# A change to a kernel

A Trainium2 kernel in Tile. Each change is traced through the code before it is run; then its result is given, and at the end why.

## The inputs

From the reference program:

~~~python
D_MODEL = 1024
BATCH = 1
SEQ = 512
DEPTH = 1
PLE_DIM = 256
CHUNK = 128
A_GROUPS = 8
A_GROUP_DIM = D_MODEL // A_GROUPS
A_WIDTH = A_GROUPS * A_GROUP_DIM
B_HEADS = 8
B_QK_DIM = 64
B_V_DIM = 2 * B_QK_DIM
B_QK_WIDTH = B_HEADS * 2 * B_QK_DIM
B_WIDTH = B_HEADS * B_V_DIM
Q_BLOCK = 128
ROPE_THETA = 10000.0
LN_EPS = 1e-5
RMS_EPS = 1e-5
DEEPNORM_ALPHA = (2 * DEPTH) ** 0.25
DEEPNORM_BETA = (8 * DEPTH) ** -0.25
IN_SIZES = (A_WIDTH, A_WIDTH, A_WIDTH, B_QK_WIDTH, B_QK_WIDTH, B_WIDTH, B_WIDTH, D_MODEL, D_MODEL)
IN_WIDTH = sum(IN_SIZES)
IN_OFFSETS = tuple(int(o) for o in np.cumsum(IN_SIZES)[:-1])
B_V_OFFSET = 3 * A_WIDTH + 2 * B_QK_WIDTH
kernel_name = "hybrid_gmlp_diffattn_gated_deepnorm"
_drawn_inputs = setup_inputs
def setup_inputs(seed: int = 0) -> dict:
    key = jax.random.key(seed)
    ks = jax.random.split(key, 24)
    f32 = jnp.float32
    nrm = lambda k, shape, scale: jax.random.normal(k, shape, f32) * scale
    x = nrm(ks[0], (BATCH, SEQ, D_MODEL), 1.0)
    p = nrm(ks[1], (DEPTH, BATCH, SEQ, PLE_DIM), 1.0)
    offset = jax.random.randint(ks[2], (BATCH, 1), 0, 1024, dtype=jnp.int32)
    positions = offset + jnp.arange(SEQ, dtype=jnp.int32)[None, :]
    w_in = nrm(ks[3], (DEPTH, D_MODEL, IN_WIDTH), D_MODEL ** -0.5)
    w_in = w_in.at[:, :, B_V_OFFSET:B_V_OFFSET + B_WIDTH].multiply(DEEPNORM_BETA)
    a_ln_g = 1.0 + nrm(ks[4], (DEPTH, A_WIDTH), 0.05)
    a_ln_b = nrm(ks[5], (DEPTH, A_WIDTH), 0.02)
    a_w_s = nrm(ks[6], (DEPTH, A_GROUPS, CHUNK, CHUNK), CHUNK ** -0.5)
    a_b_s = 1.0 + nrm(ks[7], (DEPTH, A_GROUPS, CHUNK), 0.1)
    b_lam_q1 = nrm(ks[8], (DEPTH, B_QK_DIM), 0.1)
    b_lam_k1 = nrm(ks[9], (DEPTH, B_QK_DIM), 0.1)
    b_lam_q2 = nrm(ks[10], (DEPTH, B_QK_DIM), 0.1)
    b_lam_k2 = nrm(ks[11], (DEPTH, B_QK_DIM), 0.1)
    b_subln_g = 1.0 + nrm(ks[12], (DEPTH, B_V_DIM), 0.05)
    w_branch_a = nrm(ks[13], (DEPTH, A_WIDTH, D_MODEL), A_WIDTH ** -0.5 * DEEPNORM_BETA)
    w_branch_b = nrm(ks[14], (DEPTH, B_WIDTH, D_MODEL), B_WIDTH ** -0.5 * DEEPNORM_BETA)
    w_out = nrm(ks[15], (DEPTH, D_MODEL, D_MODEL), D_MODEL ** -0.5 * DEEPNORM_BETA)
    w_ple = nrm(ks[16], (DEPTH, PLE_DIM, D_MODEL), PLE_DIM ** -0.5 * DEEPNORM_BETA)
    w_ple_gate = nrm(ks[17], (DEPTH, D_MODEL, D_MODEL), D_MODEL ** -0.5)
    ln_g = 1.0 + nrm(ks[18], (DEPTH, D_MODEL), 0.05)
    ln_b = nrm(ks[19], (DEPTH, D_MODEL), 0.02)
    return {"x": x, "p": p, "positions": positions, "w_in": w_in,
            "a_ln_g": a_ln_g, "a_ln_b": a_ln_b, "a_w_s": a_w_s, "a_b_s": a_b_s,
            "b_lam_q1": b_lam_q1, "b_lam_k1": b_lam_k1, "b_lam_q2": b_lam_q2, "b_lam_k2": b_lam_k2,
            "b_subln_g": b_subln_g, "w_branch_a": w_branch_a, "w_branch_b": w_branch_b,
            "w_out": w_out, "w_ple": w_ple, "w_ple_gate": w_ple_gate,
            "ln_g": ln_g, "ln_b": ln_b}
def setup_inputs(seed=0):
    import zlib
    import numpy as np
    out = dict(_drawn_inputs(seed))
    spreads = {}
    factors = {'a_ln_g': 36.242,
     'a_ln_b': 64.0,
     'a_b_s': 8.0,
     'b_lam_q1': 7.441,
     'b_lam_k1': 24.402,
     'b_lam_q2': 38.399,
     'b_lam_k2': 12.436,
     'b_subln_g': 21.502,
     'ln_b': 2.847}
    for name, (base, spread) in spreads.items():
        noise = np.random.default_rng([zlib.crc32(name.encode()), seed]).standard_normal(out[name].shape)
        drawn = base * np.exp(spread * noise) if base else spread * noise
        out[name] = __import__('jax').numpy.asarray(drawn.astype(out[name].dtype))
    for name, factor in factors.items():
        out[name] = (out[name] * factor).astype(out[name].dtype)
    return out
~~~

## The kernel

This version passes the check below. Parts that the changes do not touch are left out, as marked.

~~~python
import heapq
import math
from contextlib import ExitStack
import numpy as np
import concourse.bass as bass
import concourse.tile as tile
from concourse import mybir
from concourse._compat import with_exitstack
from concourse.masks import make_identity
F32 = mybir.dt.float32
F32R = mybir.dt.float32r
BF16 = mybir.dt.bfloat16
I32 = mybir.dt.int32
AF = mybir.ActivationFunctionType
OP = mybir.AluOpType
AX = mybir.AxisListType
P = 128
D = 1024
T = 512
KT = D // P
NT = T // P
NH = 8
DK = 64
HALF = DK // 2
PLE = 256
ALPHA = 2.0 ** 0.25
LAM_INIT = 0.2
EPS = 1e-5
BIG = 1e30
WARM = 9
GATE = 6
ASK = 14
# ... lines 33 to 39 stand in the diff
COMBINE = (10, 10, 13, 11)
TURN = (23, 24, 32, 27)
VALUES = (34, 36, 41, 41)
TAIL = (2, 14, 26, 44)
# ... lines 44 to 62 stand in the diff
RESIDUE = (30, 18)
def two_pi_parts():
    rest, parts = 2.0 * math.pi, []
    for bits in (5, 1, 7, 7):
        e = math.floor(math.log2(rest)) - bits + 1
        q = math.floor(rest / 2.0 ** e) * 2.0 ** e
        parts.append(q)
        rest -= q
    parts.append(float(np.float32(rest)))
    return parts
def feature_units(off, n):
    return [("f", [off + g * P + c for c in range(P)]) for g in range(n)]
# ... lines 75 to 86 stand in the diff
UA, VA, ZA, QO, KO, VO, ZB, GA, GB = (i * D for i in range(9))
QUARTERS = {"11": (0, 1), "21": (2, 3), "12": (4, 5), "22": (6, 7)}
CHAINS = (("a", "11"), ("c", "21"), ("a", "12"), ("b", "22"), ("a", "22"), ("b", "12"), ("a", "21"))
READY = ("11", "21", 0, "22", 1, 2, 3)
MAKING = ((0, "begin", "11"), (2, "begin", "22"), (0, "add", "12"), (2, "add", "12"),
          (1, "begin", 0), (1, "add", "22"), (3, "begin", 1), (3, "add", "21"))
def plan():
    units, steps, made_of = [], [], {}
    def add(name, w, us):
        for u in us:
            steps.append((name, len(units), "", None))
            units.append((w, u))
    def quad(name, w, us):
        first, last = len(units), {}
        units.extend((w, u) for u in us)
        for chain, quarter in CHAINS:
            for j in range(2):
                steps.append((name, first + QUARTERS[quarter][j], chain, last.get((chain, j))))
                last[chain, j] = len(steps) - 1
    def ready_quad(name, w, us):
        first = len(units)
        units.extend((w, u) for u in us)
        for what in READY:
            for j in range(2):
                unit = ("sum", what, j) if isinstance(what, int) else first + QUARTERS[what][j]
                steps.append((name, unit, "xy"[j], None))
        for q, us in QUARTERS.items():
            made_of[q] = [first + u for u in us]
# ... lines 115 to 126 stand in the diff
    quad("gb", "in", token_units(GB))
    quad("pg", "pg", token_units(0))
    add("ple", "ple", [("p", 1), ("p", 0)])
    ready_quad("wb", "b", token_units(0))
    add("wa", "a", token_units(0))
    add("out", "out", token_units(0))
    return units, steps, made_of
UNITS, STEPS, MADE_OF = plan()
FOLLOWS = {step[3]: i for i, step in enumerate(STEPS) if step[3] is not None}
def pack(ws):
    out = np.empty((len(UNITS), P, 1024), np.float32)
    for i, (w, u) in enumerate(UNITS):
        a = ws[w]
        if u[0] == "f":
            cols = u[1]
            if cols[-1] - cols[0] == P - 1:
                s = a[:, cols[0]:cols[0] + P]
            else:
                s = a[:, cols]
            out[i] = s.reshape(KT, P, P).transpose(1, 0, 2).reshape(P, 1024)
# ... lines 147 to 155 left out
def bcast(ap, n, parts=P):
    return bass.AP(tensor=ap.tensor, offset=ap.offset, ap=[[0, parts], [1, n]])
@with_exitstack
def hybrid_layer(ctx: ExitStack, tc: tile.TileContext, a, out: bass.AP):
    nc = tc.nc
    pe, dve, act, pool, sp = nc.tensor, nc.vector, nc.scalar, nc.gpsimd, nc.sync
    ctx.enter_context(tc.manual_schedule())
    consts = ctx.enter_context(tc.tile_pool(name="consts", bufs=1))
    wraw = ctx.enter_context(tc.tile_pool(name="wraw", bufs=3))
    wsp = ctx.enter_context(tc.tile_pool(name="wsp", bufs=4))
    big = ctx.enter_context(tc.tile_pool(name="big", bufs=1))
    psum = ctx.enter_context(tc.tile_pool(name="psum", bufs=1, space=bass.MemoryType.PSUM))
    dram = ctx.enter_context(tc.tile_pool(name="dram", bufs=1, space=bass.MemoryType.DRAM))
    def pbank(tag, bufs):
        return psum.tile([P, T], F32, tag=tag, name=f"ps_{tag}", bufs=bufs)
    def pp():
        return pbank("pp", 3)
    def main_banks():
        return [pp(), pp(), pp(), pbank("tx", 1)]
# ... lines 175 to 178 left out
    def later(n, fn, *args):
        clock[1] += 1
        heapq.heappush(agenda, (clock[0] + n, clock[1], fn, args))
# ... lines 182 to 191 left out
    def three(ps, s_h, s_l, m_h, m_l, first, last, read_within=False):
        product(ps, s_h, m_h, first, False, read_within)
# ... lines 194 to 198 left out
    def cut(h, l, x, alone=False):
        if alone:
            dve.tensor_copy(h, x)
        else:
            act.activation(h, x, AF.Copy)
        dve.tensor_tensor(out=l, in0=x, in1=h.bitcast(F32), op=OP.subtract)
    sums = []
    wsd = dram.tile([4, 2, P, 1024], F32, name="wsd")
    def weights(unit):
        return W[unit] if isinstance(unit, int) else wsd[unit[1], unit[2]]
    def make_sums(at):
        def step(n, what, of, j):
            source = weights(("sum", of, j) if isinstance(of, int) else MADE_OF[of][j])
            if what == "add":
                pool.dma_start(out=wsd[n, j], in_=source, accum_op=OP.add, max_dma_last_dim=4096)
            else:
                sp.dma_start(out=wsd[n, j], in_=source)
        for i, (n, what, of) in enumerate(MAKING):
            for j in range(2):
                later(at[i] + 12 * j, step, n, what, of, j)
    def load(u, pieces=1, first=sp):
# ... lines 220 to 228 left out
        n = 1024 // pieces
        raw[u] = r
        for j in range(pieces):
            queue = sp if j else first
            queue.dma_start(out=r[:, j * n:(j + 1) * n], in_=weights(unit)[:, j * n:(j + 1) * n])
            yield
    def follow(u):
        if u in FOLLOWS:
            raw[FOLLOWS[u]] = raw[u]
            pool.dma_start(out=raw[u], in_=W[STEPS[FOLLOWS[u]][1]], accum_op=OP.add)
# ... lines 239 to 243 left out
    def prep(u, pieces=1):
        if u < len(STEPS) and u not in split:
            run(load(u))
            h, l = parts_of(u)
            n = 1024 // pieces
            for j in range(pieces):
# ... lines 250 to 253 left out
    def spread(u, high=HIGH[0], low=LOW[0]):
# ... lines 255 to 257 left out
        def high_part():
            act.activation(h, raw[u], AF.Copy)
        def low_part():
            dve.tensor_tensor(out=l, in0=raw[u], in1=h.bitcast(F32), op=OP.subtract)
# ... lines 262 to 264 left out
    def next_unit(name):
# ... lines 266 to 273 left out
        return split.pop(u)
    def next_pair(name, i):
# ... lines 276 to 282 left out
        def ask(at, v, fits=lambda chain: True):
            if v < len(STEPS) and fits(STEPS[v][2]):
                later(at, lambda: run(load(v)))
        for v in range(u + 4, u + 8):
            ask(1, v, lambda chain: chain in ("x", "y"))
        within = [bool(v < len(STEPS) and STEPS[v][2]) for v in range(u, u + 6)]
        ask(1 if within[2] else 20, u + 6)
        ask(9, u + 5, lambda chain: chain != "b" and chain != "c")
        ask(12, u + 7, lambda chain: chain != "a" and (chain or within[4]))
        for j, at in enumerate(SPLITS.get(name, SPLITS[""])):
            spread(u + 2 + j, *(BEHIND if i == 5 and j and name != "wb" else at))
        return split.pop(u), split.pop(u + 1)
# ... lines 295 to 297 left out
    def feature_group(ps, name, mh, ml):
        h, l = next_unit(name)
        for k in range(KT):
            s = slice(k * P, (k + 1) * P)
            three(ps, h[:, s], l[:, s], mh[:, k, :], ml[:, k, :], k == 0, k == KT - 1)
    def token_chunk(banks, name, sh, sl):
        for k in range(KT):
# ... lines 305 to 307 left out
            for t in range(NT):
                ts = slice(t * P, (t + 1) * P)
                three(banks[t], sh[:, k, ts], sl[:, k, ts], h[:, m], l[:, m], k == 0, k == KT - 1)
    zeros = big.tile([P, T], BF16, name="zeros", tag="Y")
# ... lines 312 to 315 left out
    xh = big.tile([P, KT, T], F32R, name="xh", tag="X0")
    xl = big.tile([P, KT, T], F32R, name="xl", tag="X1")
    xr = big.tile([P, KT, T], F32, name="xr", tag="U")
    arrive = [load(u, 2, sp if u else act) for u in range(3)]
    next(arrive[0])
    for k in range(KT):
        sp.dma_start(out=xr[:, k, :], in_=a["xT"][k * P:(k + 1) * P, :])
# ... lines 323 to 328 left out
    pool.affine_select(out=mask[:, T - P:], in_=mask[:, T - P:], compare_op=OP.is_ge, fill=-BIG,
                       base=0, pattern=[[-1, P]], channel_multiplier=1)
# ... lines 331 to 338 left out
    lamv = consts.tile([P, 4, DK], F32, name="lamv")
    def load_constants():
        sp.dma_start(out=g08, in_=a["subln_g"].rearrange("a p -> p a"))
        for i, n in enumerate(("q1", "k1", "q2", "k2")):
            sp.dma_start(out=lamv[:, i, :], in_=bcast(a["lam_" + n], DK))
    attn = ExitStack()
    ap_ = attn.enter_context(tc.tile_pool(name="attn", bufs=1))
    v = ap_.tile([P, NT, D], F32, name="v")
    def small(shape, name, bufs=6):
        return consts.tile(shape, F32, name=name, tag=name, bufs=bufs)
    def rope_tables():
        pos = ap_.tile([P, P], I32, name="pos", tag="m", bufs=6)
        ang = ap_.tile([P, P], F32, name="ang", tag="m", bufs=6)
        n = ap_.tile([P, P], F32, name="nn", tag="m", bufs=6)
        made = [ap_.tile([P, P], F32, name="made", tag="m", bufs=6) for _ in range(2)]
        spread_out = dram.tile([2, P, P], F32, name="tables")
        magic = 1.5 * 2.0 ** 23
        near = float(np.float32(2 * math.pi))
        def ask_positions():
            pool.dma_start(out=invf, in_=a["invf"])
            for c in range(NT):
                pool.dma_start(out=pos[c * HALF:(c + 1) * HALF, :],
                             in_=bcast(a["pos"][:, c * P:(c + 1) * P], P, HALF))
# ... lines 362 to 364 left out
        def reduce(parts):
            dve.tensor_scalar(out=n, in0=ang, scalar1=1.0 / (2 * math.pi), scalar2=magic,
                              op0=OP.mult, op1=OP.add)
            dve.tensor_scalar(out=n, in0=n, scalar1=magic, scalar2=None, op0=OP.subtract)
            for c in parts:
                dve.scalar_tensor_tensor(out=ang, in0=n, scalar=-c, in1=ang, op0=OP.mult, op1=OP.add)
        def sines():
            pi32 = float(np.float32(math.pi))
            dve.tensor_scalar(out=ang, in0=ang, scalar1=pi32, scalar2=-pi32, op0=OP.min, op1=OP.max)
            dve.scalar_tensor_tensor(out=n, in0=ang, scalar=-1.0, in1=ang, op0=OP.mult, op1=OP.max)
            act.activation(made[0], ang, AF.Sin)
            act.activation(made[1], n, AF.Sin, bias=halfpi[:, 0:1], scale=-1.0)
        def put():
            for i, t in enumerate(made):
                act.dma_start(out=spread_out[i], in_=t)
# ... lines 380 to 386 stand in the diff
        angles()
        reduce(two_pi_parts())
        yield
        reduce((near, float(np.float32(2 * math.pi - near))))
        sines()
        later(TABLES[0], put)
        later(TABLES[1], get)
        yield
    tables = rope_tables()
    next(tables)
    cuts = [prep(u, 2) for u in range(3)]
    for k in range(KT):
        cut(xh[:, k, :], xl[:, k, :], xr[:, k, :], k == 0)
# ... lines 400 to 406 left out
    def lam_dots():
        junk = small([P, DK], "junk", 1)
        for i in range(2):
            dve.tensor_tensor(out=junk, in0=lamv[:, 2 * i, :], in1=lamv[:, 2 * i + 1, :], op=OP.mult)
            dve.tensor_reduce(out=lamd[:, i:i + 1], in_=junk, axis=AX.X, op=OP.add)
# ... lines 412 to 414 left out
    def lam():
        dve.tensor_tensor(out=neglam, in0=lame[:, 1:2], in1=lame[:, 0:1], op=OP.subtract)
        dve.tensor_scalar(out=neglam, in0=neglam, scalar1=-LAM_INIT, scalar2=None, op0=OP.add)
    tmp = []
    def pairs(turn):
        one, two = [pp(), pp()], [pp(), pbank("tx", 1)]
        return (one, two)[not turn], (one, two)[turn], [pbank("sc", 2) for _ in range(2)]
    def of_parts(h, l, k0, t0):
        def at(t, k):
            ts = slice(t0 + t * P, t0 + (t + 1) * P)
            return h[:, k0 + k, ts], l[:, k0 + k, ts]
        return at
    def of_sum(parts, c):
        def at(t, k):
            ts = slice(t * P, (t + 1) * P)
            return parts[0][:, c, k, ts], parts[1][:, c, k, ts]
        return at
    def operands(h, l, parts):
        s1, s2, n4, s3 = parts if callable(parts[0]) else [of_sum(parts, c) for c in range(4)]
        return (of_parts(h, l, 0, 0), of_parts(h, l, 4, 0), s1, n4, s2, s3, of_parts(h, l, 4, 2 * P))
    def quad(name, left, banks, place, done, last=None):
        X, Y, Z = banks
        kept = {}
        def keep(key, bank):
            kept[key] = tmp[0](key[0])
            act.activation(kept[key], bank, AF.Copy)
        def block(c, t, first, second, op, spare):
            z = place(c, t)
            z = spare if z is None else z
            dve.tensor_tensor(out=z, in0=first, in1=second, op=op)
# ... lines 445 to 447 left out
        def after2(t):
            s1 = kept.pop(("s1", t))
            block(0, t, X[t], s1, OP.add, s1)
# ... lines 451 to 455 left out
        def block_of_6(t):
            s2 = kept.pop(("s2", t))
            block(1, t, Z[t], s2, OP.subtract, s2)
        def after7(t):
            s5 = kept.pop(("s5", t))
            block(1, 2 + t, s5, Y[t], OP.subtract, s5)
        def after4(t):
            z = place(0, 2 + t)
            done(0, 2 + t, tmp[0]("z") if z is None else z, Y[t])
        steps = ((Y, True, after1), (X, True, after2), (Z, True, after5), (Z, False, None),
                 (Y, False, after6), (Y, False, after7), (Y, False, after4))
        for i, (bank, first, after) in enumerate(steps):
            w = next_pair(name, i)
            if i == 6 and last:
                last()
            for t in range(2):
                for k in range(4):
                    h, l = w[k // 2]
                    m = slice((k % 2) * T, (k % 2 + 1) * T)
# ... lines 475 to 481 stand in the diff
        def quarter(k, t):
            return source[:, k:k + 2, t * 2 * P:(t + 1) * 2 * P]
        def piece(kp, j):
            x11, x12 = quarter(2 * kp, 0), quarter(4 + 2 * kp, 0)
            x21, x22 = quarter(2 * kp, 1), quarter(4 + 2 * kp, 1)
            op, x, y = ((OP.subtract, x21, x22), (OP.subtract, made.get(0), x11),
                        (OP.add, made.get(1), x12), (OP.subtract, x11, x21))[j]
            m, h, l = (tile_of(i, j, kp) for i in range(3))
            made[j] = m
            dve.tensor_tensor(out=m, in0=x, in1=y, op=op)
            def store(i, part):
                act.dma_start(out=store_to[i, 2 * j + kp],
                              in_=part.rearrange("p a b -> p (a b)").bitcast(F32))
            def high():
                act.activation(h, m, AF.Copy)
                store(0, h)
            def low():
                dve.tensor_tensor(out=l, in0=m, in1=h.bitcast(F32), op=OP.subtract)
                later(5, store, 1, l)
            later(steps[0], high)
            later(steps[1], low)
# ... lines 503 to 509 stand in the diff
            m.append(ap_.tile([P, T], F32, name="m", tag="m", bufs=6))
            dve.tensor_tensor(out=m[-1], in0=bank, in1=table, op=OP.mult)
        def join():
# ... lines 513 to 547 stand in the diff
                feature_group(bank, name, xh, xl)
            later(at[2 * i], turn, bank, cs)
# ... lines 550 to 556 stand in the diff
        def out_of():
            for i, bank in enumerate(banks):
                act.activation(yb[0][:, 2 * p + i, :], bank, AF.Silu)
        later(at, out_of)
    def attention(p, begin, stretch=1.0):
        todo = {}
        def scores(h, i):
            n = (i + 1) * P
            q, k0, k1 = stacks["q", h], stacks["k", h], stacks["kx", h]
            sc = [pbank("sc", 2) for _ in range(2)]
            for m in range(2):
                for o, kk in enumerate((k0, k1)):
# ... lines 569 to 575 stand in the diff
                                         accum_out=st[:, m:m + 1])
                if m == 0:
                    dve.tensor_scalar(out=st[:, 0:1], in0=st[:, 0:1], scalar1=-math.log(T),
                                      scalar2=None, op0=OP.add)
                act.activation(pr[m][:, :n], pr[m][:, :n], AF.Exp, bias=st[:, m:m + 1], scale=-1.0,
                               accum_out=st[:, 2 + m:3 + m])
            todo[h, i] = pr, st
# ... lines 583 to 596 stand in the diff
        def transposes(h, i):
            n = (i + 1) * P
            ad = todo[h, i]
            tr = pbank("tr", 1)
            for j in range(i + 1):
                pe.transpose(tr[:, j * P:(j + 1) * P], ad[:, j * P:(j + 1) * P], ident)
            at = ap_.tile([P, T], F32, name="at", tag="at", bufs=2)
            act.activation(at[:, :n], tr[:, :n], AF.Copy)
            todo[h, i] = at
        def values(h, i):
            at = todo.pop((h, i))
            if i == 0:
                todo["po", h] = pbank("po", 1)
            po = todo["po", h]
            for j in range(i + 1):
                pe.matmul(po[:, i * P:(i + 1) * P], at[:, j * P:(j + 1) * P],
# ... lines 613 to 619 stand in the diff
            dve.tensor_scalar(out=on, in0=on, scalar1=2.0 ** 64, scalar2=-2.0 ** 64, op0=OP.min, op1=OP.max)
            sq = ap_.tile([P, NT, P], F32, name="sq", tag="at", bufs=2)
            act.activation(sq, on, AF.Square, scale=2.0 ** -8)
            todo["sq", h] = on, sq
        def norm(h):
            on, sq = todo["sq", h]
            ss = small([P, NT], "ss", 2)
            f = small([P, NT], "f", 2)
            ok = small([P, NT], "ok", 2)
            dve.tensor_reduce(out=ss, in_=sq, axis=AX.X, op=OP.add)
            dve.tensor_scalar(out=ok, in0=ss, scalar1=2.0 ** 112, scalar2=None, op0=OP.is_lt)
            dve.tensor_scalar(out=ss, in0=ss, scalar1=2.0 ** 112, scalar2=2.0 ** 16 / P,
                              op0=OP.min, op1=OP.mult)
            dve.tensor_scalar(out=ss, in0=ss, scalar1=EPS, scalar2=None, op0=OP.add)
            pool.tensor_tensor(out=f, in0=ss, in1=mhalf[:, :NT], op=OP.pow)
            pool.tensor_tensor(out=f, in0=f, in1=ok, op=OP.mult)
            todo["f", h] = f
        def scale(h):
            on, _ = todo["sq", h]
            f = todo.pop(("f", h))
            pool.tensor_tensor(out=on, in0=on, in1=f[:, :, None].to_broadcast([P, NT, P]), op=OP.mult)
        def turned(h):
            on, _ = todo.pop(("sq", h))
            tr = pbank("tx" if h < NH - 1 else "tr", 1)
            for i in range(NT):
# ... lines 645 to 647 left out
        at = begin
        for hd in range(2):
            h = 2 * p + hd
            for i in range(NT):
                n = round(at)
# ... lines 653 to 656 left out
                at += PERIOD[i] * stretch
            n += VALUES[NT - 1]
            for d, fn in zip(TAIL, (squares, norm, scale, turned)):
                later(n + d, fn, h)
    later(LAMBDAS[0], load_constants)
    for n, fn in zip(LAMBDAS[1:], (lam_dots, lam_exps, lam)):
        later(n, fn)
    xsy = big.tile([P, 2, 2, 4, 2 * P], F32R, name="xsy", tag="Y")
    pieces = {}
    def sums_of_x(at, steps):
# ... lines 667 to 669 left out
        def place(j, kp, part):
            if j % 2 == 0:
                return xsy[:, j // 2, part, 2 * kp:2 * kp + 2, :]
            i = 4 * (j // 2) + 2 * kp + part
            tag, bufs = (("p0", 3), ("p1", 3), ("at", 2))[i // 3]
            pieces[j, kp, part] = ap_.tile([P, 2, 2 * P], F32R, name="piece", tag=tag, bufs=bufs)
            return pieces[j, kp, part]
        def piece(j, kp):
            if kp == 0 and j < 2:
                raws[j] = ap_.tile([P, 2, 2, 2 * P], F32, name="raw", tag="kq"[j], bufs=3)
            x11, x12 = quarter(2 * kp, 0), quarter(4 + 2 * kp, 0)
            x21, x22 = quarter(2 * kp, 1), quarter(4 + 2 * kp, 1)
            m, other = (raws[i][:, kp] if i in raws else None for i in ((0, 1), (1, 0), (1, 0), (0, 1))[j])
            op, x, y = ((OP.subtract, x21, x22), (OP.subtract, other, x11),
                        (OP.add, m, x12), (OP.subtract, x11, x21))[j]
            dve.tensor_tensor(out=m, in0=x, in1=y, op=op)
            h, l = place(j, kp, 0), place(j, kp, 1)
            def high():
                act.activation(h, m, AF.Copy)
            def low():
# ... lines 690 to 706 stand in the diff
            if j % 2 == 0:
                return tuple(xsy[:, j // 2, part, k, ts] for part in range(2))
            return tuple(pieces[j, k // 2, part][:, k % 2, ts] for part in range(2))
        return at
    sums[:] = [lambda: ap_.tile([P, 1024], F32, name="wa", tag="kx", bufs=3)]
    sums_of_x(SUMS_OF_X, (4, 9))
    first_kq = main_banks()
    for k in range(KT):
        if k % 2 == 0:
            h, l = next_unit("kq")
# ... lines 717 to 725 stand in the diff
            run(load(u + j))
    yb = []
    def place_yb():
        yb.append(big.tile([P, NH, T], F32, name="yb", tag="Y"))
    def place_v(c, t):
        return v[:, t, c * T:(c + 1) * T]
    def v_done(c, t, z, source):
# ... lines 733 to 750 stand in the diff
        rope("k", p)
# ... lines 752 to 779 stand in the diff
    post = ctx.enter_context(tc.tile_pool(name="post", bufs=1))
    sums[:] = [lambda: post.tile([P, 1024], F32, name="wa", tag="wa", bufs=3)]
    tmp[0] = lambda name: post.tile([P, T], F32, name=name, tag="t", bufs=6)
    def sum_tiles():
        return [post.tile([P, 4, 4, 2 * P], F32R, name=n, tag=tag) for n, tag in (("xsh", "P0"), ("xsl", "P1"))]
    xs = sum_tiles()
    of_x = operands(xh, xl, xs)
    load_first_sums("va")
    def load_sum(parts, source, c):
# ... lines 789 to 796 stand in the diff
    aux = post.tile([P, 2, 8, P], F32, name="aux", tag="R")
    wsT, bst = aux[:, 0], aux[:, 1]
    def mask_ws():
        pool.affine_select(out=wsT, in_=wsT, compare_op=OP.is_ge, fill=0.0, base=0,
                           pattern=[[0, 8], [1, P]], channel_multiplier=-1)
    later(190, sp.dma_start, wsT, a["wsT"])
    later(215, sp.dma_start, ga_t, bcast(a["a_ln_g"], D))
    later(240, sp.dma_start, ba_t, bcast(a["a_ln_b"], D))
    later(265, sp.dma_start, bst.rearrange("p g t -> p (g t)"), bcast(a["a_b_s"], D))
    later(290, mask_ws)
    za_groups(range(HELD, KT), lambda: tmp[0]("sz"))
    def rstd_of(st):
        mv = small([P, 2], "mv")
        dve.bn_aggr(out=mv, in_=st)
        dve.tensor_scalar(out=mv[:, 1:2], in0=mv[:, 1:2], scalar1=EPS, scalar2=None, op0=OP.add)
        rs = small([P, 1], "rs")
        pool.tensor_tensor(out=rs, in0=mv[:, 1:2], in1=mhalf[:, 0:1], op=OP.pow)
        return mv, rs
    def va_done(c, t, z, source):
        act.activation(z, source, AF.Gelu)
    def va_norm(t):
        st = small([P, 2, 6], "vst", 4)
        z = va[:, t, :]
        for c in range(2):
            dve.bn_stats(out=st[:, c, :], in_=va[:, t, c * T:(c + 1) * T])
        mv, rs = rstd_of(st)
        def centre():
            dve.scalar_tensor_tensor(out=z, in0=z, scalar=mv[:, 0:1], in1=ga_t,
                                     op0=OP.subtract, op1=OP.mult)
        def shift():
            dve.scalar_tensor_tensor(out=z, in0=z, scalar=rs[:, 0:1], in1=ba_t,
                                     op0=OP.mult, op1=OP.add)
        later(8, centre)
        later(16, shift)
    def spatial(g):
        sa = pbank("tr" if g % 2 else "po", 1)
        for t in range(NT):
            pe.matmul(sa[:, t * P:(t + 1) * P], va[:, t, g * P:(g + 1) * P], wsT[:, g, :],
                      start=True, stop=True)
        def gated():
            y = ua[:, g, :]
            y2 = tmp[0]("y")
            dve.tensor_tensor(out=y2.rearrange("p (n t) -> p n t", n=NT),
                              in0=sa.rearrange("p (n t) -> p n t", n=NT),
                              in1=bst[:, None, g, :].to_broadcast([P, NT, P]), op=OP.add)
# ... lines 842 to 844 left out
    for t in range(NT):
        later(NORM[t], va_norm, t)
    for g in range(KT):
        later(SPATIAL[0] + SPATIAL[1] * g, spatial, g)
    gates = {n: dram.tile([NT, 2, P, T], F32, name=f"gate_{n}") for n in ("ga", "gb")}
    def gate_done(name):
        def done(c, t, z, source):
            act.activation(z, source, AF.Sigmoid)
            sp.dma_start(out=gates[name][t, c], in_=z)
        return done
    quad("ga", of_x, pairs(False), lambda c, t: None, gate_done("ga"))
    quad("gb", of_x, pairs(True), lambda c, t: None, gate_done("gb"))
    phl = []
    def load_p():
        phl.append(post.tile([P, 2, 2, T], F32R, name="phl", tag="R"))
        for k in range(2):
            pt = tmp[0]("pt")
            sp.dma_start(out=pt, in_=a["pT"][k * P:(k + 1) * P, :])
            later(40 + 12 * k, cut, phl[0][:, 0, k, :], phl[0][:, 1, k, :], pt)
    later(64, load_p)
    base = post.tile([P, NT, D], F32, name="base", tag="V")
    def embedding_gate(c, t, z, source):
        act.activation(z, source, AF.Sigmoid)
    quad("pg", of_x, pairs(False), lambda c, t: base[:, t, c * T:(c + 1) * T], embedding_gate)
    gate = {}
    def load_gate(name, c, t):
        gate[name, c, t] = tmp[0]("gate")
        sp.dma_start(out=gate[name, c, t], in_=gates[name][t, c])
    def embed(c, t, bank):
        z = base[:, t, c * T:(c + 1) * T]
        dve.tensor_tensor(out=z, in0=bank, in1=z, op=OP.mult)
    def residue(c, t):
        z = base[:, t, c * T:(c + 1) * T]
        x = tmp[0]("x")
        sp.dma_start(out=x, in_=a["x"][t * P:(t + 1) * P, c * T:(c + 1) * T])
        later(20, lambda: dve.scalar_tensor_tensor(out=z, in0=x, scalar=ALPHA, in1=z,
                                                   op0=OP.mult, op1=OP.add))
    ybh = big.tile([P, KT, T], F32R, name="ybh", tag="X0")
    ybl = big.tile([P, KT, T], F32R, name="ybl", tag="X1")
# ... lines 884 to 888 left out
    banks = other_banks(), [tx, pp(), pp(), pp()]
    for i, (g, half) in enumerate([(g, 0) for g in range(KT)] + [(g, 1) for g in range(4, KT)]):
        later(CUT_YB[0] + CUT_YB[1] * i, cut_yb, g, half)
    for i, c in enumerate((0, 2, 1, 3)):
        later(4 + 22 * i, load_sum, ys, ysd, c)
    for c in (1, 0):
        h, l = next_unit("ple")
        for t in range(NT):
            ts = slice(t * P, (t + 1) * P)
            for k in range(2):
                m = slice(k * T, (k + 1) * T)
                three(banks[c][t], phl[0][:, 0, k, ts], phl[0][:, 1, k, ts], h[:, m], l[:, m], k == 0, k == 1)
            later(1, embed, c, t, banks[c][t])
    ya = []
    def cut_ya(g):
        cut(ya[0][:, g, :], ya[1][:, g, :], ua[:, g, :])
    def begin_ya():
        ya.extend(post.tile([P, KT, T], F32R, name=n, tag=tag) for n, tag in (("yah", "P0"), ("yal", "P1")))
        for g in range(KT):
            later(CUT_YA[0] + CUT_YA[1] * g, cut_ya, g)
    mb = []
    def place_b(c, t):
        if not mb:
            mb.append(big.tile([P, NT, D], F32, name="mb", tag="Y"))
        return mb[0][:, t, c * T:(c + 1) * T]
    def mb_done(c, t, z, source):
        dve.tensor_tensor(out=z, in0=source, in1=gate.pop(("gb", c, t)), op=OP.mult)
    def load_gates_b(c, t, tag):
        two = post.tile([P, 2, T], F32, name="two", tag=tag)
        gate["gb", c, t], gate["gb", c, t + 1] = two[:, 0, :], two[:, 1, :]
        sp.dma_start(out=two, in_=gates["gb"][t:t + 2, c].rearrange("t p n -> p t n"))
    for i, (c, t) in enumerate(((0, 0), (1, 0), (1, 2), (0, 2))):
        later(GATES_B[i], load_gates_b, c, t, "gb"[i % 2])
# ... lines 922 to 924 left out
    lg = post.tile([P, D], F32, name="lg", tag="g")
# ... lines 926 to 935 left out
    def merge_turn(c, t, m):
        bank = pp() if c else pbank("sc", 2)
        for j in range(4):
            pe.transpose(bank[:, j * P:(j + 1) * P], m[:, j * P:(j + 1) * P], ident)
        at = slice(4 * c, 4 * c + 4), slice(t * P, (t + 1) * P)
# ... lines 941 to 944 left out
    for c in range(2):
        banks = main_banks() if c else other_banks()
# ... lines 947 to 966 left out
    banks = other_banks()
# ... lines 968 to 971 left out
    for t in range(NT):
        ts = slice(t * P, (t + 1) * P)
        n = T if t < NT - 1 else T // 2
        for j in range(T // n):
            bank = pp()
# ... lines 977 to 1022 left out
~~~

## The check

Each version is built for the chip and then run in the instruction-level simulator with its race detector on. The run must end, and the outputs must be finite and agree with the reference within bounds. A version can fail by a data race, a semaphore race, a deadlock, NaN or inf, wrong values, a read of memory that it has not written, or a refusal by the build. The simulator fills memory that was never written with NaN and refuses most reads of bytes that still belong to an earlier tile. Tile gives a tile its slot at its first write; tiles of one tag take their slots in the order in which the code first writes them, while other ready work may be reordered; a deadlock over slots is found when the kernel is built.

## Change 1, to the kernel above

~~~diff
--- before.py
+++ after.py
@@ -33,7 +33,9 @@
 EARLY_ASK = ("k", "q", "zb")
 HIGH = (2,)
 LOW = (12,)
-ROPE = (2, 6, 8, 14, 18, 24)
+ROPE = (2, 6, 8, 14, 18)
+STACK = (14, 4)
+SWAP = 172
 BEGIN = 14
 STRETCH = 1.0
 PERIOD = (13, 16, 20, 23)
@@ -44,19 +46,20 @@
 NORM = (4, 50, 148, 172)
 SPLITS = {"wb": ((4, 7), (13, 16)), "": ((1, 4), (8, 12))}
 BEHIND = (8, 14)
+GELU = 22
+SILU = (20,)
 SPATIAL = (222, 22)
 MAKE = (2, 26, 146, 170, 290, 314, 440, 490)
 TABLES = (30, 44)
-TURN_K = (8, 11, 14, 17, 20, 26, 30, 66)
-TURN_Q = (36, 40, 44, 48, 54, 118, 122, 142)
-LAMBDAS = (110, 240, 268, 330)
-FIRST_GATE = 120
-SWAP = 116
-SUMS_OF_X = (60, 66, 76, 82, 126, 132, 190, 200)
-STORES = ((130, 6), (142, 6), (200, 6), (250, 6))
+TURN_K = (8, 11, 14, 17, 20, 26, 30)
+TURN_Q = (36, 40, 44, 48, 54, 60, 64)
+LAMBDAS = (130, 250, 334, 344)
+FIRST_GATE = 168
+SUMS_OF_X = (60, 66, 76, 82, 112, 118, 98, 104)
 SUMS_OF_Y = (90, 120, 150, 180, 250, 268, 286, 304)
-XS = (4, 26)
-HELD = 2
+XS = (2, 8, 30, 13)
+EARLY = 1
+HELD = 3
 CUT_YB = (2, 6)
 CUT_YA = (4, 6)
 GATES_B = (14, 40, 62, 126)
@@ -75,12 +78,8 @@
 def rope_units(off, pair):
     out = []
     for a in range(2):
-        cols = []
-        for hd in range(2):
-            for m in range(2):
-                base = off + (2 * pair + hd) * P + m * DK + a * HALF
-                cols += list(range(base, base + HALF))
-        out.append(("f", cols))
+        first = off + 2 * pair * P + a * HALF
+        out.append(("f", [first + u * DK + r for r in range(HALF) for u in range(4)]))
     return out
 def token_units(off):
     return [("t", off + c * T, kk) for c in range(2) for kk in range(4)]
@@ -115,12 +114,13 @@
     cols = [c for _, u in rope_units(KO, 0) + rope_units(QO, 0) for c in u]
     add("kq", "in", [("c", cols, kk) for kk in range(4)])
     add("zb", "in", feature_units(ZB, 2))
+    add("ua", "in", feature_units(UA, EARLY))
     quad("v", "in", token_units(VO))
     for p in range(1, 4):
         add("k", "in", rope_units(KO, p))
         add("q", "in", rope_units(QO, p))
         add("zb", "in", feature_units(ZB + 2 * p * P, 2))
-    add("ua", "in", feature_units(UA, KT))
+    add("ua", "in", feature_units(UA + EARLY * P, KT - EARLY))
     add("za", "in", feature_units(ZA, 8))
     quad("va", "in", token_units(VA))
     quad("ga", "in", token_units(GA))
@@ -380,7 +380,7 @@
         def get():
             for i, (queue, t) in enumerate(((sp, sn), (pool, cs))):
                 for u in range(4):
-                    queue.dma_start(out=t[u * HALF:(u + 1) * HALF, :].rearrange("f (c j) -> f c j", c=NT),
+                    queue.dma_start(out=t[u:P:4, :].rearrange("f (c j) -> f c j", c=NT),
                                    in_=spread_out[i].rearrange("(c f) j -> f c j", c=NT))
         ask_positions()
         yield
@@ -475,7 +475,6 @@
                     three(bank[t], *left[i](t, k), h[:, m], l[:, m], first and k == 0, k == 3, True)
                 if after:
                     later(1, after, t)
-    xsd = dram.tile([2, 8, P, T], F32, name="xsd")
     ysd = dram.tile([2, 8, P, T], F32, name="ysd")
     def sums_of(source, store_to, tile_of, at, steps):
         made = {}
@@ -503,7 +502,7 @@
         for i, n in enumerate(at):
             later(n, piece, i // 4, i % 4)
     stacks = {}
-    def rope(name, p, banks=None, at=None, swaps=10):
+    def rope(name, p, banks=None, at=None, stack=STACK):
         A, B = banks or (pp(), pp())
         m, parts = [], []
         def turn(bank, table):
@@ -513,35 +512,33 @@
             pool.tensor_tensor(out=m[0], in0=m[0], in1=m[3], op=OP.subtract)
             pool.tensor_tensor(out=m[2], in0=m[2], in1=m[1], op=OP.add)
         def high():
+            parts.append(ap_.tile([P, 4, T], F32R, name="hl", tag="hl"))
             for j in range(2):
-                h = ap_.tile([P, T], F32R, name=f"h{j}", tag=f"h{j}")
-                act.activation(h, m[2 * j], AF.Copy)
-                parts.append(h)
+                act.activation(parts[0][:, j, :], m[2 * j], AF.Copy)
         def low():
+            hl = parts[0]
             for j in range(2):
-                l = ap_.tile([P, T], F32R, name=f"l{j}", tag=f"l{j}")
-                pool.tensor_tensor(out=l, in0=m[2 * j], in1=parts[j].bitcast(F32), op=OP.subtract)
-                parts.append(l)
-        def stack(swaps):
+                pool.tensor_tensor(out=hl[:, 3 - j, :], in0=m[2 * j], in1=hl[:, j, :].bitcast(F32),
+                                   op=OP.subtract)
             for hd in range(2):
-                s = ap_.tile([P, 2, T], F32R, name=name, tag=name, bufs=3)
-                stacks[name, 2 * p + hd] = s
-                for b, src in enumerate((parts[0], parts[1], parts[2], parts[3])):
-                    for i in range(2):
-                        u = 2 * hd + i
-                        queue = pool if name == "q" and p == 0 and i else sp
-                        queue.dma_start(out=s[b * HALF:(b + 1) * HALF, i, :].bitcast(F32),
-                                           in_=src[u * HALF:(u + 1) * HALF, :].bitcast(F32))
-            if name == "k":
-                for hd in range(2):
-                    later(swaps + 10 * hd, swap, 2 * p + hd)
-        def swap(h):
+                later(stack[0] + stack[1] * hd, get, hd)
+        def get(hd):
+            h = 2 * p + hd
+            for n in ("k", "kx") if name == "k" and p else (name,):
+                s = ap_.tile([P, 2, T], F32R, name=n, tag=n, bufs=3)
+                stacks[n, h] = s
+                for i in range(2):
+                    rows = parts[0][2 * hd + i:P:4]
+                    if n == "kx":
+                        rows = rows[:, ::-1]
+                    sp.dma_start(out=s[:, i, :].bitcast(F32), in_=rows.bitcast(F32))
+            if name == "k" and p == 0:
+                later(SWAP + 6 * hd, change_over, h)
+        def change_over(h):
             s = ap_.tile([P, 2, T], F32R, name="kx", tag="kx", bufs=3)
             stacks["kx", h] = s
-            k = stacks["k", h]
-            for b in range(2):
-                sp.dma_start(out=s[b * DK:(b + 1) * DK, :, :].bitcast(F32),
-                             in_=k[(1 - b) * DK:(2 - b) * DK, :, :].bitcast(F32))
+            for b in range(4):
+                sp.dma_start(out=s[b:P:4].bitcast(F32), in_=stacks["k", h][3 - b:P:4].bitcast(F32))
         at = at or ROPE[:2] + ROPE
         for i, bank in enumerate((A, B)):
             if not banks:
@@ -550,7 +547,6 @@
             later(at[2 * i + 1], turn, bank, sn)
         for n, fn in zip(at[4:], (join, high, low)):
             later(n, fn)
-        later(at[7], stack, swaps)
     def gate_b(p, banks, at):
         for bank in banks:
             feature_group(bank, "zb", xh, xl)
@@ -569,7 +565,9 @@
                     pe.matmul(sc[m][:, :n], q[:, m, i * P:(i + 1) * P], kk[:, m, :n],
                               start=o == 0, stop=o == 1)
             pr = [ap_.tile([P, T], F32, name=f"p{m}", tag=f"p{m}", bufs=3) for m in range(2)]
-            st = small([P, 4], "st")
+            if i == 0:
+                todo["st", h] = small([P, NT, 4], "sth", 2)
+            st = todo["st", h][:, i, :]
             for m in range(2):
                 dve.tensor_tensor_reduce(out=pr[m][:, :n], in0=sc[m][:, :n], in1=mask[:, T - n:],
                                          scale=-(DK ** -0.5), scalar=3e38, op0=OP.add, op1=OP.min,
@@ -583,14 +581,11 @@
         def combine(h, i):
             n = (i + 1) * P
             pr, st = todo[h, i]
-            if i == 0:
-                todo["r0", h] = small([P, NT], "r0h", 2)
             r1 = small([P, 1], "r1")
             dve.reciprocal(out=r1, in_=st[:, 3:4])
             rho = small([P, 1], "rho")
             dve.tensor_scalar(out=rho, in0=r1, scalar1=st[:, 2:3], scalar2=neglam[:, 0:1],
                               op0=OP.mult, op1=OP.mult)
-            dve.reciprocal(out=todo["r0", h][:, i:i + 1], in_=st[:, 2:3])
             dve.scalar_tensor_tensor(out=pr[0][:, :n], in0=pr[1][:, :n], scalar=rho[:, 0:1],
                                      in1=pr[0][:, :n], op0=OP.mult, op1=OP.add)
             todo[h, i] = pr[0]
@@ -613,7 +608,8 @@
                           v[:, j, h * P:(h + 1) * P], start=j == 0, stop=j == i)
         def squares(h):
             po = todo.pop(("po", h))
-            r0 = todo.pop(("r0", h))
+            r0 = small([P, NT], "r0h", 2)
+            dve.reciprocal(out=r0, in_=todo.pop(("st", h))[:, :, 2])
             on = ap_.tile([P, NT, P], F32, name="on", tag="on")
             dve.tensor_tensor(out=on, in0=po.rearrange("p (i d) -> p i d", i=NT),
                               in1=r0[:, :, None].to_broadcast([P, NT, P]), op=OP.mult)
@@ -690,17 +686,8 @@
                 dve.tensor_tensor(out=l, in0=m, in1=h.bitcast(F32), op=OP.subtract)
             later(steps[0], high)
             later(steps[1], low)
-        def store(j, part):
-            act.dma_start(out=xsd[part, 2 * j:2 * j + 2].rearrange("e p t -> p e t"),
-                         in_=xsy[:, j // 2, part].rearrange("p (e a) t -> p e (a t)", e=2).bitcast(F32))
-        def store_piece(j, kp, part):
-            act.dma_start(out=xsd[part, 2 * j + kp],
-                         in_=pieces[j, kp, part].rearrange("p a b -> p (a b)").bitcast(F32))
         for i, n in enumerate(at):
             later(n, piece, i // 2, i % 2)
-        for j, (n, apart) in enumerate(STORES):
-            for i in range(2 if j % 2 == 0 else 4):
-                later(n + apart * i, *((store, j, i) if j % 2 == 0 else (store_piece, j, i // 2, i % 2)))
     def of_piece(j):
         def at(t, k):
             ts = slice(t * P, (t + 1) * P)
@@ -717,9 +704,18 @@
         for i, bank in enumerate(first_kq):
             s = slice((k % 2) * T + i * P, (k % 2) * T + (i + 1) * P)
             three(bank, h[:, s], l[:, s], xh[:, k, :], xl[:, k, :], k == 0, k == KT - 1)
-    rope("k", 0, first_kq[:2], TURN_K, SWAP)
+    rope("k", 0, first_kq[:2], TURN_K)
     rope("q", 0, first_kq[2:], TURN_Q)
     gate_b(0, (pbank("tr", 1), pbank("po", 1)), FIRST_GATE)
+    ua = big.tile([P, KT, T], F32, name="ua", tag="U")
+    def ua_out(g, bank):
+        act.activation(ua[:, g, :], bank, AF.Copy)
+    def ua_groups(groups):
+        for g in groups:
+            bank = pp()
+            feature_group(bank, "ua", xh, xl)
+            later(2, ua_out, g, bank)
+    ua_groups(range(EARLY))
     def load_first_sums(name):
         u = min(u for u in range(len(STEPS)) if STEPS[u][0] == name)
         for j in range(2):
@@ -733,18 +729,10 @@
         if source is not z:
             act.activation(z, source, AF.Copy)
     tmp.append(lambda name: ap_.tile([P, T], F32, name=name, tag="m", bufs=6))
-    later(FIRST_GATE - 1, place_yb)
+    later(FIRST_GATE - 24 * EARLY - 1, place_yb)
     quad("v", operands(xh, xl, [of_piece(j) for j in range(4)]),
          ([pp(), pp()], [pbank("sc", 2) for _ in range(2)], [pp(), pbank("tx", 1)]), place_v, v_done)
     sums.clear()
-    ua = big.tile([P, KT, T], F32, name="ua", tag="U")
-    def ua_out(g, bank):
-        act.activation(ua[:, g, :], bank, AF.Copy)
-    def ua_groups(groups):
-        for g in groups:
-            bank = pp()
-            feature_group(bank, "ua", xh, xl)
-            later(2, ua_out, g, bank)
     make_sums(MAKE)
     for p in range(1, 4):
         attention(p - 1, BEGIN)
@@ -752,28 +740,38 @@
         rope("q", p)
         gate_b(p, (pp(), pp()), GATE)
     attention(3, BEGIN, STRETCH)
+    parts_of_y = []
     def of_rope(i, j, kp):
         if kp:
             return post.tile([P, 2, 2 * P], F32R if i else F32, name=f"s{i}", tag="t", bufs=6)
-        tag, bufs = (("m", 6), (f"h{j % 2}", 1), (f"l{j % 2}", 1))[i]
-        return ap_.tile([P, 2, 2 * P], F32R if i else F32, name="s" + tag, tag=tag, bufs=bufs)
+        if i == 0:
+            return ap_.tile([P, 2, 2 * P], F32, name="sm", tag="m", bufs=6)
+        if not parts_of_y:
+            parts_of_y.append(ap_.tile([P, 4, 2, 2 * P], F32R, name="hl", tag="hl"))
+        return parts_of_y[0][:, j % 2 * 2 + i - 1]
     sums_of(yb[0], ysd, of_rope, SUMS_OF_Y, (10, 18))
-    ua_groups(range(KT))
+    ua_groups(range(EARLY, KT))
     def ua_gelu(g):
         act.activation(ua[:, g, :], ua[:, g, :], AF.Gelu)
     def za_groups(groups, tile_of):
         def gate_a(g, bank):
             sz = tile_of()
-            act.activation(sz, bank, AF.Silu)
+            def silu(source):
+                act.activation(sz, source, AF.Silu)
+                later(4, times)
             def times():
                 dve.tensor_tensor(out=ua[:, g, :], in0=ua[:, g, :], in1=sz, op=OP.mult)
-            later(4, times)
+            if g < len(SILU):
+                act.activation(sz, bank, AF.Copy)
+                later(SILU[g], silu, sz)
+            else:
+                silu(bank)
         for g in groups:
             bank = pp()
             feature_group(bank, "za", xh, xl)
             later(2, gate_a, g, bank)
     for g in range(KT):
-        later(4 + 2 * g, ua_gelu, g)
+        later(GELU + 2 * g, ua_gelu, g)
     za_groups(range(HELD), lambda: ap_.tile([P, T], F32, name="sz", tag="m", bufs=6))
     flush(8)
     attn.close()
@@ -789,8 +787,30 @@
         for i, part in enumerate(parts):
             sp.dma_start(out=part[:, c].rearrange("p (e a) t -> p e (a t)", e=2).bitcast(F32),
                          in_=source[i, 2 * c:2 * c + 2].rearrange("e p t -> p e t"))
-    for i, c in enumerate((0, 2, 1, 3)):
-        later(XS[0] + XS[1] * i, load_sum, xs, xsd, c)
+    def sums_again(at, steps):
+        x = {}
+        def ask(kp):
+            if kp:
+                two = post.tile([P, 2, 2, T], F32, name="xt", tag="R")
+                x[kp] = two[:, 0], two[:, 1]
+            else:
+                x[kp] = [post.tile([P, 2, T], F32, name="xt", tag=tag) for tag in "gb"]
+            for i in range(2):
+                k = 4 * i + 2 * kp
+                sp.dma_start(out=x[kp][i], in_=a["xT"][k * P:(k + 2) * P, :].rearrange("(k p) t -> p k t", p=P))
+        def piece(kp, j):
+            x11, x12, x21, x22 = (x[kp][i][:, :, t * 2 * P:(t + 1) * 2 * P] for t in range(2) for i in range(2))
+            c, m, op, first, second = ((0, x22, OP.subtract, x21, x22), (3, x21, OP.subtract, x11, x21),
+                                       (1, x11, OP.subtract, x22, x11), (2, x12, OP.add, x11, x12))[j]
+            h, l = (part[:, c, 2 * kp:2 * kp + 2, :] for part in xs)
+            dve.tensor_tensor(out=m, in0=first, in1=second, op=op)
+            later(steps[0], lambda: act.activation(h, m, AF.Copy))
+            later(steps[1], lambda: dve.tensor_tensor(out=l, in0=m, in1=h.bitcast(F32), op=OP.subtract))
+        for kp in range(2):
+            later(at[0] + at[1] * kp, ask, kp)
+            for j in range(4):
+                later(at[2] + at[3] * (4 * kp + j), piece, kp, j)
+    sums_again(XS, (5, 10))
     va = post.tile([P, NT, D], F32, name="va", tag="V")
     ga_t = post.tile([P, D], F32, name="ga_t", tag="g")
     ba_t = post.tile([P, D], F32, name="ba_t", tag="b")
~~~

### Trace

1. Hunks in order.
   - Constants: `ROPE` loses its eighth entry. `STACK`, `GELU`, `SILU` and `EARLY` are new, and `SWAP`, `LAMBDAS`, `FIRST_GATE`, `SUMS_OF_X`, `XS` and `HELD` change.
   - `rope_units`: column order becomes `r` outer, `u` inner.
   - `plan`: one `ua` unit moves ahead of `v`.
   - Table `get`: writes partitions `u:P:4`.
   - `xsd` and its stores are removed.
   - `rope`: one `hl` tile [P,4,T] replaces `h0,h1,l0,l1`. `get` builds `k`, `q`, `kx`, and `change_over` serves pair 0.
   - Attention: `sth` [P,NT,4], with the reciprocal moved into `squares`.
   - `ua` (tag U) is written earlier, and `place_yb` moves.
   - `of_rope` takes tag `hl`. `za` group 0 gets a late Silu.
   - `sums_again` rebuilds `xs` from `a["xT"]` through tags g, b, R.

2. Column layout. The old base was `off+(2*pair+hd)*P+m*DK+a*HALF`. With u=2*hd+m it equals `first+u*DK`. Element 4r+u of the new list is `first + u*DK + r`, so partition 4r+u carries frequency r of unit u. Last minus first is 31+192=223, not 127, so `pack` takes the gather branch. Table row f lands on `t[u:P:4]`, partition 4f+u, the same frequency. The two orders agree.

3. Do the stacks contract correctly? `high` writes planes 0 and 1 as h0, h1. `low` writes `3 - j`: plane 3 = l0, plane 2 = l1. `rows = parts[0][2*hd+i:P:4]` is [32,4,512], and walked in order it gives s partition 4r+b = (h0,h1,l1,l0)[b]. The reversed `kx` gives (l0,l1,h1,h0). So q·k holds hh and ll for both halves, and q·kx holds h0·l0, h1·l1, l1·h1, l0·h0: the full product. `change_over` copies `k[3-b:P:4]` into `s[b:P:4]`, the same reversal.

4. Is that DMA legal? The source's dim 0 steps partitions (step 4, count 32). The plane dim steps inside a row, which is the form the Trainium skill's DMA page requires. Destination [128,512] and source [32,4,512] have equal counts, 65,536, but different ranks, and `::-1` gives a negative step inside the partition. Nothing printed refuses either, though no earlier line has the same form. A small doubt about the build remains.

5. `hl` has one slot. Does a later `high` precede an earlier reader? `first_kq` uses 8*4*3=96 ticks.
   - Pair 0: k low is at 96+30=126 and its gets at 140 and 144. q high is at 96+60=156.
   - Pair p: k's B group ends at 48, high 62, low 66, gets 80 and 84. q high comes at 96+14=110, its gets at 128 and 132. The next k high is at 144+62=206.
   - Every reader is written before the next occupant.

6. `kx` has three slots. Pair 0's change-overs are at 140+172=312 and 144+6+172=322, inside the v quad (168 to 336). Relative to the quad's start they fall at 144 and 154, against the old 134 and 144, so the weight tiles of tag `kx` have had more time. Scores of head 0 run at 350, 363, 379, 399. Head 3's `k` and `kx` are written at 336+84=420, after 399. Pair 2's come at 560 and 564, when heads 1 and 2 have finished scoring (471 and 543). No slot cycle appears.

7. Early `ua` takes tag U from `xr`. Are all `xr` readers written first? The last x piece is at 118, and `ua_out` is at 168+2=170. `quarter`'s source lines are left out; with `xr` as source the order still holds. The bank `pp` is turned before 170, and the next `pp` tiles start at 192.

8. Reordered x pieces: j=3 now runs at 98 and 104, before j=2 at 112 and 118. j=3 overwrites raw 0, whose last readers are j=0's low (75) and j=1 (82). j=2 uses raw 1 and x12 only, and j=1's low is at 91. The quad needs j=0 at 216, j=2 at 240, j=1 at 264 and j=3 at 288, all after the lows. `xsy`'s last use is step 3, ending at 264. `place_yb` runs at 168+143=311 and the gate output at 144+168=312, so `yb` takes tag Y after them.

9. Lambda: constants at 130, dots 250, exps 334, lam 344. The first `combine` reads `neglam` at 350+10=360, so it is written in time.

10. `sth`: each i has its own column block, and `accum_out` fills columns 2 and 3. `squares` runs about 92 ticks after a head begins and reads `[:, :, 2]`, [P,4], after all four exps. Head h+2 starts 144 ticks later with two slots, so none is overrun. `combine` still reads its own slice.

11. Tail of attention: `ua_groups` 7*24=168 plus 3*24=72 gives 240, the old 192+48. Head 7's `turned` is at 14+72+49+41+44=220, before close. Of the `za` groups, g=0 copies at 26, Silu 46, multiply 50, and its gelu is at 22. g=2 is at 74 and its multiply is queued for 76, inside `flush(8)` just as 52 was inside 56. y pieces with kp=0 finish at 180+23=203. `piece` at 250 first touches `post`, which exists after 248.

12. `of_rope` planes: j=0 uses 0,1; j=1 uses 2,3; j=2 reuses 0,1 at 160 and later. j=0's stores are written at 100 and 113. They touch the same tile, so Tile orders the overwrite.

13. `sums_again` values. The generator order is t outer, i inner, giving x11, x12, x21, x22 as in `quarter`.
    - j=0: x22 := x21−x22 = s1, c=0.
    - j=1: x21 := x11−x21 = s3, c=3.
    - j=2: x11 := s1−x11 = s2, c=1.
    - j=3: x12 := s2+x12 = n4, c=2.
    - This matches `operands`. In-place outputs destroy nothing needed later.

14. Its timing and tags: asks at 2 and 10, pieces 30 to 121, last low 131. The va quad starts after 5*24=120, reads c=0 at 168 (written by 92) and c=2 at 192 (by 131). Tags g, b, R hold 4, 4 and 8 KiB, the same as `ga_t`, `ba_t`, `aux`, whose first writes are at 190 and later. Slots go at first write, so `xt` comes first although `tile()` is called later. No printed use of `xsd` survives.

15. Weight order: `plan` and the calls both put one `ua` between `zb` and `v`. The lookahead in `next_unit` is left out, so its slot use is not judged.

16. Forecast: no printed line gives a fault. The riskiest new access is the reversed read of `hl` into `kx`. It is closed by the matching plane order `3 - j` and by the gets at 80 and 84 preceding the next `high` at 110. The remaining doubt is build acceptance of the reversed, rank-differing DMA and the unseen loader. A pass is expected.

Verdict before the run: it passes the check (chance of passing: 80 in 100).

### Result

The version passed the check.

## Why change 1 passed

A near version deadlocked:

~~~text
DeadlockException: Deadlock detected!
Tile kx_470 (needed by I-471, InstDMACopy from kernel.py::533) is waiting for a slot of tag 'kx' (without tag= or offset=, a tile's tag is its name) of pool 'attn' (bufs=3); all of that tag's slots are held by kx_458, wa_275, wa_311.
Tile hl_492 (needed by I-493, InstActivation from kernel.py::516) is waiting for a slot of tag 'hl' (without tag= or offset=, a tile's tag is its name) of pool 'attn' (bufs=1); all of that tag's slots are held by hl_416.
If the tiles on a line above must be live at the same time, raise bufs= for their tag or give some of them another tag.
  line 1031, in kernel: with tile.TileContext(nc) as tc:
~~~

From that version to this one:

~~~diff
--- before.py
+++ after.py
@@ -36,4 +36,5 @@
 ROPE = (2, 6, 8, 14, 18)
 STACK = (14, 4)
+SWAP = 172
 BEGIN = 14
 STRETCH = 1.0
@@ -53,5 +54,5 @@
 TURN_K = (8, 11, 14, 17, 20, 26, 30)
 TURN_Q = (36, 40, 44, 48, 54, 60, 64)
-LAMBDAS = (130, 280, 316, 376)
+LAMBDAS = (130, 250, 334, 344)
 FIRST_GATE = 168
 SUMS_OF_X = (60, 66, 76, 82, 112, 118, 98, 104)
@@ -524,5 +525,5 @@
         def get(hd):
             h = 2 * p + hd
-            for n in ("k", "kx") if name == "k" else ("q",):
+            for n in ("k", "kx") if name == "k" and p else (name,):
                 s = ap_.tile([P, 2, T], F32R, name=n, tag=n, bufs=3)
                 stacks[n, h] = s
@@ -532,4 +533,11 @@
                         rows = rows[:, ::-1]
                     sp.dma_start(out=s[:, i, :].bitcast(F32), in_=rows.bitcast(F32))
+            if name == "k" and p == 0:
+                later(SWAP + 6 * hd, change_over, h)
+        def change_over(h):
+            s = ap_.tile([P, 2, T], F32R, name="kx", tag="kx", bufs=3)
+            stacks["kx", h] = s
+            for b in range(4):
+                sp.dma_start(out=s[b:P:4].bitcast(F32), in_=stacks["k", h][3 - b:P:4].bitcast(F32))
         at = at or ROPE[:2] + ROPE
         for i, bank in enumerate((A, B)):
~~~

The tightest place is the tag `kx` (three slots) before the `v` quad. `sums[:]` takes its `wa` tiles from that tag, and pair 0's swapped keys need it too.

In the near version, `for n in ("k", "kx") if name == "k"` writes both swapped stacks straight from `hl`, at ticks 140 and 144. The quad runs only from 168 to 336. The message shows the slots held by kx_458, wa_275 and wa_311. So I-471 waits. It is the copy in `get`, and its source `rows` is a slice of `parts[0]`, the `hl` tile; the one `hl` tile holding the slot is hl_416. That keeps the single `hl` slot, so I-493 cannot write hl_492. The message does not print the closing edge. Likely, the engine work that would release the `wa` tiles stands behind I-493 on ScalarE or I-471 on the `sp` queue.

Here `if name == "k" and p` leaves `kx` out for pair 0. `change_over` reads `stacks["k", h]` instead, at 312 and 322. `hl` is then free once the plain `k` copies end, before the `high` at 156, and `kx` is first asked for late in the quad. Later pairs may copy directly because the tag then holds only swapped keys. That a tile keeps its slot until its accesses are done is inferred from the message's "held by"; the message does not state the rule.

On a chip. No chip run of this version is shown, and a pass in the simulator leaves that open.

The trace in hindsight. Step 6 decided it, with step 5: change-overs at 312 and 322 inside the quad at 168 to 336, and every printed `hl` reader before the next `high`. Step 6 names the weight tiles sharing `kx`, but "have had more time" is a comparison and counts no `wa` release. It also does not say that a direct `kx` copy would hold `hl`.

One detail of step 1 is false: `ROPE` has six entries before and five after, so it loses its sixth; it is the list `ROPE[:2] + ROPE` that loses its eighth. Nothing later rests on this, and the other recounts agree.

Step 7 assumed `xr` as the source and step 15 left the lookahead unjudged. Both rest on left-out lines, as does the loader doubt in step 16. The result settles step 4's doubt about the build accepting the reversed, rank-differing copy, and the loader doubt for this schedule.

To carry over. When a change writes a copy directly from a single-slot tile into a tag that weight tiles share, check that the destination slot is free at that moment; otherwise the waiting copy also holds its source, and the source tag's next writer waits too.
